# A change to a kernel

A Trainium2 kernel in raw Bass. Each change is traced through the code before it is run; then its result is given, and at the end why.

## The inputs

From the reference program:

~~~python
D_MODEL = 1024
BATCH = 1
SEQ = 256
DEPTH = 1
N_MIXERS = 3
CONF_CONV_WIDTH = 31
POOL_WINDOWS = (2, 4, 8, 16)
POOL_GROUPS = len(POOL_WINDOWS)
POOL_GROUP_DIM = D_MODEL // POOL_GROUPS
SHORT_CONV_WIDTH = 3
FFN_CONV_WIDTH = 3
D_FF = 2816
RMS_EPS = 1e-6
LN_EPS = 1e-5
N_A = (DEPTH + N_MIXERS - 1) // N_MIXERS
N_B = (DEPTH + N_MIXERS - 2) // N_MIXERS
N_C = (DEPTH + N_MIXERS - 3) // N_MIXERS
DEPTH_2 = 2
CHUNK = 64
N_MEM = 256
HEAD_DIM = 64
MIX_WIDTH = (D_MODEL * 3) // 4
N_MIX_HEADS = MIX_WIDTH // HEAD_DIM
MEM_WIDTH = D_MODEL - MIX_WIDTH
N_MEM_HEADS = MEM_WIDTH // HEAD_DIM
DECAY_LORA = 64
AAA_LORA = 64
GATE_LORA = 128
Q_BLOCK = 128
N_MIXERS_2 = 2
N_RWKV = (DEPTH_2 + 1) // 2
N_SB = DEPTH_2 // 2
ALPHA = (2 * DEPTH_2) ** 0.25
BETA = (8 * DEPTH_2) ** -0.25
LNX_EPS = 64e-5
RWKV_SHIFT = 3 * MIX_WIDTH + DECAY_LORA + AAA_LORA + GATE_LORA
RWKV_IN = RWKV_SHIFT + MEM_WIDTH
SB_IN = 3 * MIX_WIDTH + MEM_WIDTH
_drawn_inputs = setup_inputs
def setup_inputs(seed=0):
    out = dict(first_inputs(seed))
    for name, value in second_inputs(seed + 1).items():
        if name != "x":
            out[name + "_2"] = value
    return out
def setup_inputs(seed=0):
    import zlib
    import numpy as np
    out = dict(_drawn_inputs(seed))
    spreads = {}
    factors = {'norm_pre_mix': 3.3,
     'norm_post_mix': 3.123,
     'norm_post_ffn': 3.879,
     'a_pw1_b': 7.69,
     'a_dw_b': 4.049,
     'a_ln_g': 2.985,
     'a_ln_b': 8.0,
     'a_pw2_b': 5.195,
     'f_dw_b': 6.976,
     'rwkv_w_up_2': 8.0,
     'rwkv_k_k_2': 4.919,
     'rwkv_k_a_2': 2.982,
     'rwkv_lnx_g_2': 8.0,
     'rwkv_lnx_b_2': 8.0}
    for name, (base, spread) in spreads.items():
        noise = np.random.default_rng([zlib.crc32(name.encode()), seed]).standard_normal(out[name].shape)
        drawn = base * np.exp(spread * noise) if base else spread * noise
        out[name] = __import__('jax').numpy.asarray(drawn.astype(out[name].dtype))
    for name, factor in factors.items():
        out[name] = (out[name] * factor).astype(out[name].dtype)
    return out
~~~

## The kernel

This version passes the check below. Parts that the changes do not touch are left out, as marked.

~~~python
import math
from contextlib import ExitStack
import concourse.bass as bass
from concourse import mybir
F32 = mybir.dt.float32
F32R = mybir.dt.float32r
ALU = mybir.AluOpType
ACT = mybir.ActivationFunctionType
AX_X = mybir.AxisListType.X
P = 128
SEQ, D, DFF = 256, 1024, 2816
NT = SEQ // P
KD = D // P
# ... lines 14 to 16 left out
TAPS = 32
# ... lines 18 to 20 left out
HD = 64
# ... lines 22 to 27 left out
MOD_COLS = 256
# ... lines 29 to 38 left out
ACH, BCH = 2048, 1024
# ... lines 40 to 64 left out
class Ring:
    def __init__(self, raw, parts, sems, chunks):
        self.raw, self.parts, self.chunks = raw, parts, chunks
        self.loaded, self.hi_done, self.lo_done, self.used = sems
# ... lines 69 to 73 left out
    def load(self, sp, g):
        if g >= len(self.chunks):
            return
        if g >= 2:
            sp.wait_ge(self.lo_done, g - 1)
# ... lines 79 to 87 left out
    def split_lo(self, dve, g):
        dve.wait_ge(self.hi_done, g + 1)
        w = slice(0, self.width[g])
        dve.tensor_tensor(self.parts[:, g % 2, 1, w], self.raw[:, g % 2, w], self.parts[:, g % 2, 0, w].bitcast(F32),
                          ALU.subtract).then_inc(self.lo_done, 1)
    def wait_split(self, pe, g):
        pe.wait_ge(self.lo_done, g + 1)
    def wait_used(self, eng, g):
        eng.wait_ge(self.used, g + 1)
    def part(self, g, which, lo, hi):
        return self.parts[:, g % 2, which, lo:hi]
# ... lines 99 to 120 left out
    ring_a, ring_b, first = [], [], {}
# ... lines 122 to 164 left out
def build_program(nc, A, out):
    with ExitStack() as ctx:
# ... lines 167 to 172 left out
        a_raw, a_parts = sb("a_raw", [P, 2, ACH]), sb("a_parts", [P, 2, 2, ACH], F32R)
        b_raw, b_parts = sb("b_raw", [P, 2, BCH]), sb("b_parts", [P, 2, 2, BCH], F32R)
        x_all = sb("x_tok", [P, NT, D + 2])
        x_tok = x_all[:, :, 0:D]
        actT = sb("actT", [P, 2, KD, SEQ], F32R)
# ... lines 178 to 193 left out
        ps = ctx.enter_context(nc.psum_tensor("ps", [P, 8, 512], F32))
        def carve(*shapes, limit=arena_words):
            at, got = 0, []
            for shape in shapes:
# ... lines 198 to 201 left out
                elif len(shape) == 3:
                    ap = ap.rearrange("p (a b c) -> p a b c", a=shape[0], b=shape[1])
                got.append(ap)
                at += n
            assert at <= limit, (at, limit)
            return got
# ... lines 208 to 215 left out
        ring_a = Ring(a_raw, a_parts, ([sem("a_loaded0"), sem("a_loaded1")], sem("a_hi_done"), sem("a_lo_done"),
# ... lines 217 to 219 left out
        dve_steps, act_steps, pool_steps = Steps(sem("dve_steps")), Steps(sem("act_steps")), Steps(sem("pool_steps"))
# ... lines 221 to 227 left out
        low_ready, high_ready, token_turned, token_hi, token_lo = (
            [sem(f"{n}{t}") for t in range(NT)]
            for n in ("low_ready", "high_ready", "token_turned", "token_hi", "token_lo"))
# ... lines 231 to 246 left out
        HALF = [slice(0, 512), slice(512, D)]
# ... lines 248 to 282 left out
        def keep_busy(pe, n):
            for _ in range(n):
                pe.matmul(ps[:, 1, 0:P], ident[:], ident[:], start=True, stop=True)
        def turn_tokens(pe, i, t):
            for h, ready in enumerate((low_ready[t], high_ready[t])):
                pe.wait_ge(ready, i + 1)
                for k in range(4 * h, 4 * h + 4):
                    ins = pe.transpose(turned_at(i, t, k), x_tok[:, t, k * P:(k + 1) * P], ident[:])
                ins.then_inc(token_turned[t], 1)
        def token_view(yb, t):
            return yb[:, t].rearrange("p (k n) -> p k n", k=KD)
        def tokens_act(act, i, t, yb, norm):
            act.wait_ge(token_turned[t], 2 * i + 2)
            w, src = slice(t * P, (t + 1) * P), token_view(yb, t)
            for k in range(4, KD):
                ins = act.activation(src[:, k], turned_tok[:, t, k], ACT.Identity, bias=col("ln_b", norm * KD + k),
                                     scale=col("ln_g", norm * KD + k))
            act_steps.step(act, ins)
# ... lines 301 to 306 stand in the diff
                for c in range(2 * n, 2 * n + 2):
                    ins = dve.tensor_scalar(token_view(yb, t)[:, c], turned_tok[:, t, c],
# ... lines 309 to 316 stand in the diff
                                  ALU.subtract).then_inc(token_lo[t], 1)
            src = token_view(yb, t)[:, 4:KD]
            dve.wait_ge(token_hi[t], i + 2)
            dve.tensor_tensor(actT[:, 1, 4:KD, w], src, actT[:, 0, 4:KD, w].bitcast(F32),
                              ALU.subtract).then_inc(token_lo[t], 1)
        def wait_tokens(pe, k, i):
            if k == 0:
                pe.wait_ge(token_lo[0], 2 * i + 3)
                pe.wait_ge(token_lo[1], 3 * i + 1)
            elif k == 2:
                pe.wait_ge(token_lo[1], 3 * i + 2)
            elif k == 4:
                pe.wait_ge(token_lo[1], 3 * i + 3)
        def input_products(pe, out_gate, out_up, weights):
            outs = (out_gate, out_up)
            pe.wait_ge(input_hi, 2 * NT)
            pe.wait_ge(gate_lo, 1)
            for n, parts in ((0, (0, 1)), (1, (0,)), (1, (1,))):
                if n == 1:
                    pe.wait_ge(ring_a.hi_done if parts == (0,) else ring_a.lo_done, sec["ffn"] + 1)
                for k in range(KD):
                    for s in parts:
                        pe.matmul(outs[n], weights(n, k)[s], actT[:, 0, k], start=k == 0 and s == 0, stop=False)
            for h in range(2):
                pe.wait_ge(input_lo, h + 1)
                for k in range(4 * h, 4 * h + 4):
                    for n, out_ in enumerate(outs):
                        ins = pe.matmul(out_, weights(n, k)[0], actT[:, 1, k], start=False, stop=k == KD - 1)
            return ins
# ... lines 346 to 353 stand in the diff
                elif k == 4:
# ... lines 355 to 374 stand in the diff
                                     actT[:, 0, ks, FIRST].bitcast(F32), ALU.subtract)
        def norm_act_side(act, i, yb, scale, norm):
            block_root(act, i, 0, scale)
            block_high(act, i, 0, yb)
            act_steps.step(act, first_affine(act, i, yb, norm, range(6),
                                             lambda o, x, g, b: act.activation(o, x, ACT.Identity, bias=b, scale=g)))
            act.activation(actT[:, 0, ACT_COLS, FIRST], token_view(yb, 0)[:, ACT_COLS], ACT.Copy)\
                .then_inc(token_hi[0], 1)
            block_root(act, i, 1, scale)
            block_high(act, i, 1, yb)
        def norm_dve_side(dve, i, yb, scale, norm, end):
# ... lines 386 to 390 left out
            dve_steps.step(dve, first_affine(dve, i, yb, norm, range(6, KD),
                                             lambda o, x, g, b: dve.tensor_scalar(o, x, g, b, ALU.mult, ALU.add)))
            dve_steps.mark(dve.tensor_copy(actT[:, 0, DVE_COLS, FIRST], token_view(yb, 0)[:, DVE_COLS]))
            block_sum(dve, i, 1, 1, yb, scale, end)
# ... lines 395 to 401 stand in the diff
                act.wait_ge(token_turned[1], h + 1)
                act.activation(actT[:, 0, ks, SECOND], turned_tok[:, 1, ks], ACT.Copy).then_inc(token_hi[1], 1)
        def whole_dve(dve):
            for h, ks in enumerate(QUADS):
                dve.wait_ge(token_hi[1], h + 1)
                dve.tensor_tensor(actT[:, 1, ks, SECOND], turned_tok[:, 1, ks], actT[:, 0, ks, SECOND].bitcast(F32),
                                  ALU.subtract).then_inc(token_lo[1], 2 - h)
        def take_tokens(i, yb, norm):
            def on_act(act):
                if norm is None:
# ... lines 412 to 414 left out
            def on_dve(dve):
                if norm is None:
# ... lines 417 to 422 left out
        def first_block():
# ... lines 424 to 437 left out
            quad = [slice(q * QUAD, (q + 1) * QUAD) for q in range(4)]
# ... lines 439 to 493 left out
            def mod_post(pe, u):
# ... lines 495 to 497 left out
                for s, i in enumerate(unit_chunks(u)):
# ... lines 499 to 502 left out
                    else:
                        c = u - 12
                        out_ = ps[:, 7, MOD_COLS:512] if u < 12 else \
                            ps[:, 6 + c // 2, (c % 2) * MOD_COLS:(c % 2 + 1) * MOD_COLS]
                        ins = pe.matmul(out_, sel, modp[:, i % 2], start=True, stop=True)
                ins.then_inc(mod_posted, 1)
            def mod_columns(dve, u):
# ... lines 510 to 512 left out
                pair = slice(k, k + 2)
# ... lines 514 to 520 left out
            def mod_gate(dve, u):
                c = slice((u - 8) * MOD_COLS, (u - 7) * MOD_COLS)
# ... lines 523 to 535 left out
            with nc.Block() as block:
# ... lines 537 to 580 left out
                def _(pool):
# ... lines 582 to 605 left out
                    for j in range(KD):
                        if j == 0:
                            pool.wait_ge(ring_a.lo_done, g_cols + 1)
                        if j >= 2:
                            pool.wait_ge(conv_pe, j - 1)
                        weights = cols("a_dw_t", TAPS * KD)[:, j * TAPS:(j + 1) * TAPS]
# ... lines 612 to 907 left out
                def _(dve):
# ... lines 909 to 911 left out
                    def pw2_lo(c, h):
                        g, half = g_pw2 + c, slice(h * D, (h + 1) * D)
                        dve.wait_ge(ring_a.hi_done if h else w2_hi, g + 1 if h else c + 1)
                        dve.tensor_tensor(ring_a.parts[:, g % 2, 1, half], ring_a.raw[:, g % 2, half],
                                          ring_a.parts[:, g % 2, 0, half].bitcast(F32), ALU.subtract)\
                           .then_inc(ring_a.lo_done if h else w2_lo, 1)
# ... lines 918 to 932 left out
                    for u in range(4):
# ... lines 934 to 938 left out
                        if u == 3:
                            last_low(1).then_inc(ring_a.lo_done, 1)
# ... lines 941 to 1071 left out
        def ffn_stage(name, conv, norm, hand, next_a, next_b, take):
# ... lines 1073 to 1075 left out
            got, got_norm = take[2:4] if take is not None else (None, None)
            ga, gb = sec[name], sec[name, "B"]
            sa, sb_ = ga, gb
# ... lines 1079 to 1101 left out
            def _(sp):
                if conv:
                    load_row(sp, 0, A["norm_post_ffn"][0])
                elif got_norm is not None:
                    sp.wait_ge(stat_out[0], got + 1)
                    load_row(sp, 0, norm_row("g", got_norm))
                    load_row(sp, 1, norm_row("b", got_norm))
                src = FFN_SOURCES[name]
                with sp.Fori(1, BODY) as j:
                    for q in range(2):
                        sp.wait_ge(ring_a.lo_done, j * 2 + (sa + q - 1))
                        for half in range(2):
                            sp.dma_start(a_raw[:, q, half * BCH:(half + 1) * BCH].rearrange("p (k n) -> p k n", k=KD),
                                         src[half][:, :, bass.ds(j * 256 + q * P, P)])\
                                .then_inc(ring_a.loaded[q], 16)
                        sp.wait_ge(ring_b.lo_done, j * 2 + (sb_ + q - 1))
# ... lines 1118 to 1123 left out
                if last:
# ... lines 1125 to 1127 left out
                    for t in range(NT):
                        for n, ready in enumerate((low_ready[t], high_ready[t])):
# ... lines 1130 to 1134 left out
            def split_a(act, dve, q, j):
                if act is not None:
                    act.wait_ge(ring_a.loaded[q], j * 32 + (la[q] + 32))
                    act.wait_ge(ring_a.used, count(sa, q, j, 2))
                    act.activation(a_parts[:, q, 0], a_raw[:, q], ACT.Copy).then_inc(ring_a.hi_done, 1)
                else:
                    dve.wait_ge(ring_a.hi_done, count(sa, q, j))
                    dve.tensor_tensor(a_parts[:, q, 1], a_raw[:, q], a_parts[:, q, 0].bitcast(F32),
                                      ALU.subtract).then_inc(ring_a.lo_done, 1)
            def split_b(act, lo, q, j):
                if act is not None:
                    act.wait_ge(ring_b.loaded[q], j * 16 + (lb[q] + 16))
                    if isinstance(j, int) and j == BODY - 1:
                        act.wait_ge(ring_a.used, sa + NF)
# ... lines 1149 to 1151 left out
                else:
                    lo.wait_ge(ring_b.hi_done, count(sb_, q, j))
                    lo.tensor_tensor(b_of(q, j)[:, 1], b_raw[:, q], b_of(q, j)[:, 0].bitcast(F32),
                                     ALU.subtract).then_inc(ring_b.lo_done, 1)
            def first_splits(act, dve):
                if act is not None:
                    if conv:
                        act.activation(a_parts[:, 0, 0, BCH:], a_raw[:, 0, BCH:], ACT.Copy).then_inc(ring_a.hi_done, 1)
# ... lines 1160 to 1162 left out
                else:
                    if conv:
                        dve.wait_ge(ring_a.hi_done, ga + 1)
                        dve.tensor_tensor(a_parts[:, 0, 1, BCH:], a_raw[:, 0, BCH:], a_parts[:, 0, 0, BCH:].bitcast(F32),
                                          ALU.subtract).then_inc(ring_a.lo_done, 1)
                        for h in range(2):
                            ks = slice(4 * h, 4 * h + 4)
                            dve.tensor_tensor(actT[:, 1, ks], input_T[0][:, ks], actT[:, 0, ks].bitcast(F32),
                                              ALU.subtract).then_inc(input_lo, 1)
                    if conv or got_norm is not None:
                        dve.wait_ge(ring_a.hi_done, ga + 2)
                        for half, sem_ in ((slice(0, BCH), half_lo), (slice(BCH, ACH), ring_a.lo_done)):
                            dve.tensor_tensor(a_parts[:, 1, 1, half], a_raw[:, 1, half], a_parts[:, 1, 0, half].bitcast(F32),
# ... lines 1176 to 1181 left out
            def tile_in(act, q, j):
                first = isinstance(j, int) and j == 0
                act.wait_ge(ring_a.used, j * 2 + (sa + q + 1))
                if not first:
                    act.wait_ge(h_done, j * 2 + (h0 + q - 1))
                gate, up = ps[:, 4 + q, 0:SEQ], up_of(q, j)
                if conv:
                    for buf, src, half in ((cg, gate, 0), (cu, up, NF)):
# ... lines 1190 to 1193 left out
                else:
                    act.activation(cg[:, q], gate, ACT.Silu).then_inc(gated, 1)
# ... lines 1196 to 1206 left out
            def tile_conv(dve, q, j):
                n = f0 + per * q
                gate, up = ps[:, 4 + q, 0:SEQ], up_of(q, j)
                dve.wait_ge(conv_in, j * 2 + (c0 + q + 1))
                for back in (1, 2):
                    for buf, src, half in ((cg, gate, 0), (cu, up, NF)):
# ... lines 1213 to 1224 left out
            def tile_gate(dve, q, j):
                n = f0 + per * q + (2 if conv else 0)
                up = cu[:, q] if conv else up_of(q, j)
# ... lines 1228 to 1233 left out
                dve.wait_ge(f_step, j * (2 * per) + (n + 2))
                dve.tensor_tensor(h_of(q, j)[:, 1], hf[:, q], h_of(q, j)[:, 0].bitcast(F32),
                                  ALU.subtract).then_inc(h_done, 1)
            def kicked(q, j):
# ... lines 1238 to 1251 stand in the diff
                halves = (conv or got_norm is not None) and first and q == 1
                if halves:
                    pe.wait_ge(half_lo, half_at)
                else:
                    pe.wait_ge(ring_a.lo_done, j * 2 + (sa + q + 1))
                if not first and conv:
                    pe.wait_ge(conv_done, j * 2 + (c0 + q - 1))
                elif not first:
                    pe.wait_ge(h_done, j * 2 + (h0 + q - 1))
                order = range(KD)
                for n in range(2):
                    if halves and n == 1:
                        pe.wait_ge(ring_a.lo_done, sa + 2)
                    for k in order:
                        if first and q == 0 and n == 0 and take is not None:
                            wait_tokens(pe, k, got)
                        w = [a_parts[:, q, s, n * BCH + k * P:n * BCH + (k + 1) * P] for s in range(2)]
# ... lines 1269 to 1274 left out
            def down_wait(pe, q, j):
                pe.wait_ge(ring_b.lo_done, j * 2 + (sb_ + q + 1))
                pe.wait_ge(h_done, j * 2 + (h0 + q + 1))
            def down_pe(pe, q, j, start, stop):
                down_wait(pe, q, j)
                for t in range(NT):
                    for n in range(2):
                        ins = down_block(pe, q, j, t, n, start, stop)
# ... lines 1283 to 1291 stand in the diff
                    up_pe(pe, 0, 0)
                up_pe(pe, 1, 0)
                down_pe(pe, 0, 0, True, False)
                with pe.Fori(1, BODY - 2) as j:
# ... lines 1296 to 1313 left out
                for (t, n), tile in early + late:
# ... lines 1315 to 1317 left out
                    if (t, n) == BLOCKS[3] and tile == tiles[2] and not last and not conv:
                        turn_tokens(pe, hand, 0)
# ... lines 1320 to 1322 left out
                    elif tile == tiles[-1]:
                        ins.then_inc(acc_done, 1)
                if conv:
                    turn_tokens(pe, hand, 0)
                if not last:
                    keep_busy(pe, 6 if conv else 14)
            @block.scalar
            def _(act):
                if take is not None:
                    take[0](act)
# ... lines 1333 to 1341 left out
                with act.Fori(1, BODY - 2 if conv else BODY - 1) as j:
# ... lines 1343 to 1370 left out
                if conv:
# ... lines 1372 to 1386 left out
                    act.activation(actT[:, 0, :, FIRST], turned_tok[:, 0], ACT.Copy).then_inc(token_hi[0], 1)
                elif last:
# ... lines 1389 to 1393 left out
            def _(pool):
                if conv:
                    pool.wait_ge(ring_a.lo_done, ga + 2)
                    ring_b.split_lo(pool, gb)
                    ring_b.split_lo(pool, gb + 1)
                    with pool.Fori(1, BODY - 1) as j:
                        split_b(None, pool, 0, j)
                        split_b(None, pool, 1, j)
            @block.vector
            def _(dve):
                if take is not None:
# ... lines 1405 to 1411 stand in the diff
                    dve_steps.step(dve, dve.tensor_tensor(gate_f[:], gate_f[:], rows[:, 0], ALU.mult))
                def residual(op, slot, j):
                    w = bass.ds(j * RES_STEP + -RES_STEP, RES_STEP)
                    row = rows_all[:, slot, w].unsqueeze(1).to_broadcast([P, NT, RES_STEP])
                    return dve.tensor_tensor(x_all[:, :, w], x_all[:, :, w], row, op)
                def tiles_dve(j):
                    split_a(None, dve, 0, j)
                    tile_dve(dve, 1, j - 1)
                    if not conv:
                        split_b(None, dve, 0, j)
                    if got_norm is not None:
                        residual(ALU.mult, 0, j).then_inc(res_scaled, 1)
                    split_a(None, dve, 1, j)
                    tile_dve(dve, 0, j)
                    if not conv:
                        split_b(None, dve, 1, j)
                    if got_norm is not None:
                        dve.wait_ge(res_scaled, j + r0)
# ... lines 1430 to 1436 stand in the diff
                    tile_conv(dve, 1, BODY - 2)
                    split_a(None, dve, 1, BODY - 1)
                    tile_gate(dve, 1, BODY - 2)
                    tile_dve(dve, 0, BODY - 1)
                    dve.wait_ge(ring_b.lo_done, sb_ + NF - 2)
# ... lines 1442 to 1455 left out
                if conv:
# ... lines 1457 to 1464 left out
                    def updated(t):
                        dve.wait_ge(std_out[t], 1)
                        dve_steps.step(dve, dve.reciprocal(stats[:, t, 10:11], stats[:, t, 9:10]))
                        for n, ready in enumerate((low_ready[t], high_ready[t])):
# ... lines 1469 to 1474 left out
                    dve.wait_ge(token_hi[0], 1)
                    dve.tensor_tensor(actT[:, 1, :, FIRST], turned_tok[:, 0], actT[:, 0, :, FIRST].bitcast(F32),
                                      ALU.subtract).then_inc(token_lo[0], 3)
                elif last:
                    dve.wait_ge(res_done, r0 + BODY - 2)
                    dve.wait_ge(rows_loaded, own_rows_at)
                    for t in range(NT):
# ... lines 1482 to 1490 left out
                        for n, ready in enumerate((low_ready[t], high_ready[t])):
                            dve.scalar_tensor_tensor(x_tok[:, t, HALF[n]], yb[:, t, HALF[n]], stats[:, t, 14:15],
                                                     rows[:, 1, HALF[n]], ALU.mult, ALU.add).then_inc(ready, 1)
                else:
                    if got_norm is not None:
# ... lines 1496 to 1499 left out
        def ffn_views(gate, up_w, down):
            g, u = (w.rearrange("(k p) n -> p k n", p=P) for w in (gate, up_w))
            return g, u, down.rearrange("(i p) n -> i p n", p=P)
        FFN_SOURCES = {"ffn": ffn_views(A["f_up_w"][0][:, 0:DFF], A["f_up_w"][0][:, DFF:2 * DFF], A["f_down_w"][0])}
        for i in range(2):
            for f in ("ffn1", "ffn2"):
                FFN_SOURCES[f, i] = ffn_views(*(A[f"{f}_w_{n}_2"][i] for n in ("gate", "up", "down")))
# ... lines 1507 to 1514 left out
        def mem_scores_pe(pe, mqT):
            pe.wait_ge(mem_act.sem, mem_act.at("queries"))
            for h in range(NMH):
                r = slice((h % 2) * HD, (h % 2) * HD + HD)
# ... lines 1519 to 1572 left out
        def rwkv_stages(take):
# ... lines 1574 to 1589 left out
            g0 = sec["rwkv_in"]
            got = take[2]
# ... lines 1592 to 1604 left out
            def chunk_bank(c):
                return ps[:, c % 4, :].rearrange("p (n t) -> p n t", n=2)
# ... lines 1607 to 1612 left out
            def _(sp):
                for g in range(g0 + 2, g0 + 12 + 2):
                    ring_a.load(sp, g)
                    if g == g0 + 2:
# ... lines 1617 to 1620 left out
            def _(pool):
# ... lines 1622 to 1624 left out
                pool.wait_ge(token_hi[0], got + 1)
# ... lines 1626 to 1628 left out
                pool.wait_ge(token_lo[1], 3 * got + 3)
# ... lines 1630 to 1645 left out
                for h in range(2):
                    r = slice(h * HD, (h + 1) * HD)
# ... lines 1648 to 1651 left out
            def _(pe):
                def project(c):
                    order = range(KD)
                    ring_a.wait_split(pe, g0 + c)
                    if c >= 4:
# ... lines 1657 to 1664 stand in the diff
                            w = [ring_a.part(g0 + c, s, k * width + n * P, k * width + n * P + P) for s in range(2)]
                            ins = mm3(pe, chunk_bank(c)[:, n], w, [actT[:, s, k] for s in range(2)],
                                      k == order[0], k == order[-1])
                    ins.then_inc(ring_a.used, 1)
                def low_rank(r, name):
# ... lines 1670 to 1675 stand in the diff
                project(1)
                project(2)
                pe.wait_ge(lora_loaded, 48)
                pe.wait_ge(norm_act.sem, norm_act.at("low"))
                low_rank(slice(0, HD), "decay")
                project(3)
                pe.wait_ge(norm_act.sem, norm_act.at("decay"))
                low_rank(slice(HD, P), "rate")
# ... lines 1684 to 1714 left out
            def _(act):
                def take_out(c):
                    ring_a.wait_used(act, g0 + c)
                    if c == queries:
                        act.activation(mqT, chunk_bank(c), ACT.Copy, scale=HD ** -0.5)\
                           .then_inc(mem_act.up("queries"), 1)
                    for n, m in enumerate(RWKV_TILES[c]):
                        act.activation(z[:, m], chunk_bank(c)[:, n], ACT.Copy, scale=one_minus_mu[:, m:m + 1])\
                           .then_inc(act_out.up(("z", m)), 1)
                def next_hi(c):
                    ring_a.split_hi(act, g0 + c)
# ... lines 1726 to 1730 left out
                take[0](act)
# ... lines 1732 to 1785 left out
            def _(dve):
                def mix(c):
                    for n, m in enumerate(RWKV_TILES[c]):
                        dve.wait_ge(act_out.sem, act_out.at(("z", RWKV_TILES[c][-1])))
                        src = chunk_bank(c)[:, n, 0:SEQ - 1]
                        dve.scalar_tensor_tensor(z[:, m, 1:SEQ], src, col("mu", m), z[:, m, 1:SEQ],
                                                 ALU.mult, ALU.add).then_inc(dve_out.up(("z", m)), 1)
                def next_lo(c):
                    ring_a.split_lo(dve, g0 + c)
                take[1](dve)
# ... lines 1796 to 1866 left out
        def rwkv_core(R, K, V, Q, BB, BON, CUM, KK, lowg, g_up, w_end, level_mask, pair_mask, below, upto, ident2,
# ... lines 1868 to 1902 left out
            def bank(b):
                return ps[:, b, 0:H6 * HD].rearrange("p (m t) -> p m t", m=H6)
# ... lines 1905 to 1970 left out
            def split_lo(dve, c):
                dve.wait_ge(ring_a.hi_done, gw + c + 1)
                dve.tensor_tensor(parts_of(c, 1), a_raw[:, (gw + c) % 2], parts_of(c, 0).bitcast(F32),
                                  ALU.subtract).then_inc(ring_a.lo_done, 1)
# ... lines 1975 to 1984 left out
            def _(pe):
# ... lines 1986 to 2010 left out
                def one_side(p, b, lhs, rhs, l, odd):
                    for mm in range(H6):
                        out_ = packed_bank(b)[:, mm * HD // 2:(mm + 1) * HD // 2]
# ... lines 2014 to 2017 left out
                for T in range(NT):
# ... lines 2019 to 2022 left out
                        pe.wait_ge(dve_out.sem, dve_out.at((("S", 1), 0)))
# ... lines 2024 to 2079 left out
                    for c in range(2):
                        for mm in range(H6):
                            for p in range(2):
                                if not last_chunk(T, c):
                                    pe.matmul(bank(2 + 2 * c)[half[p], mm], Kt[half[c], head(mm, p)],
                                              Vt[half[c], head(mm, p)], start=mm == 0, stop=False,
                                              skip_group_check=True)
# ... lines 2087 to 2091 left out
                    for c in range(2):
                        if not first_chunk(T, c):
                            pe.wait_ge(act_out.sem, act_out.at(("U0", T, 1)))
                            pe.wait_ge(dve_out.sem, dve_out.at((("S", 0), T) if c else (("S", 1), T - 1)))
# ... lines 2096 to 2108 left out
                        if not last_chunk(T, c):
# ... lines 2110 to 2113 left out
                            for mm in range(H6):
                                for p in range(2):
                                    ins = pe.matmul(bank(2 + 2 * c)[half[p], mm], Bt[half[c], head(mm, p)],
                                                    U[half[c], p, mm], start=False, stop=True,
                                                    skip_group_check=True)
# ... lines 2119 to 2154 left out
            def _(act):
# ... lines 2156 to 2174 left out
                for T in range(NT):
                    for p in range(2):
# ... lines 2177 to 2179 left out
                        act.activation(LT[:, p], bank(p), ACT.Copy).then_inc(act_out.up(("LT", T, p)), 1)
                    token_side(T, 0)
                    for l in LV:
                        for p in range(2):
                            act.wait_ge(pe_out.sem, pe_out.at((("Z", l), T, p)))
                            act.activation(Z[:, p], bank(p), ACT.Copy).then_inc(act_out.up((("Z", l), T, p)), 1)
# ... lines 2186 to 2202 left out
                    for c in range(2):
                        act.wait_ge(pe_out.sem, pe_out.at(("A1", T, c)))
                        act.activation(A1[:, c], bank(c), ACT.Copy).then_inc(act_out.up(("A1", T, c)), 1)
                    for p in range(2):
                        act.wait_ge(pe_out.sem, pe_out.at(("U0", T, p)))
                        act.activation(U[:, p], bank(6 + p), ACT.Copy).then_inc(act_out.up(("U0", T, p)), 1)
# ... lines 2209 to 2256 left out
            def _(dve):
# ... lines 2258 to 2275 left out
                def gated(ms, T, ln, gate, y, yg):
# ... lines 2277 to 2279 left out
                    dve.wait_ge(act_out.sem, act_out.at(gate))
# ... lines 2281 to 2293 left out
                for T in range(NT):
# ... lines 2295 to 2313 left out
                    for l in LV:
# ... lines 2315 to 2326 left out
                        elif T and l == 1:
                            norm_centre(0)
                        elif T and l == 2:
                            norm_var(0)
                        elif T and l == 3:
                            norm_scale(0)
                    if T:
                        gated(slice(0, MT6), 0, ("ln", 0), ("G", 0), ("y", 0), ("yg", 0))
                    for p in range(2):
                        for name, b, dst in (("Lrk", 2, M0), ("Lrb", 4, M1)):
                            dve.wait_ge(pe_out.sem, pe_out.at((name, T, p)))
                            dve.tensor_tensor(dst[:, p], bank(b + p), bmask(upto), ALU.mult)\
                                .then_inc(dve_out.up((name, T, p)), 1)
                    split_lo(dve, 1 + T)
                    if T:
                        mix_lo(slice(0, MT6), 0, ("hi", 0), ("lo", 0))
                    for c in range(2):
                        rc = half[c]
                        if not first_chunk(T, c):
                            dve.wait_ge(act_out.sem, act_out.at(("U0", T, 1)))
                            for p in range(2):
                                dve.wait_ge(pe_out.sem, pe_out.at((("U", c), T, p)))
                                dve.tensor_tensor(U[rc, p], U[rc, p], bank(6 + p)[rc], ALU.add)\
                                    .then_inc(dve_out.up((("U", c), T, p)), 1)
                        if not last_chunk(T, c):
                            dve.wait_ge(pe_out.sem, pe_out.at((("S", c), T)))
                            w = w_end[:, :, 2 * T + c:2 * T + c + 1].to_broadcast([P, H6, HD])
                            if first_chunk(T, c):
                                ins = dve.tensor_tensor(S, bank(2), w, ALU.mult)
                            else:
                                dve.tensor_tensor(S, S, bank(2 + 2 * c), ALU.add)\
# ... lines 2358 to 2362 left out
                    for p in range(2):
                        dve.wait_ge(pe_out.sem, pe_out.at(("O", T, p)))
                        dve.tensor_tensor(O[:, :, p], O[:, :, p], bank(3 + 2 * p), ALU.add)\
# ... lines 2366 to 2374 left out
                tri = [slice(TRI * g, TRI * g + TRI) for g in range(2)]
# ... lines 2376 to 2385 left out
        def stick_stages(take, hand, got_norm):
# ... lines 2387 to 2393 left out
            g0, gw = sec["sb_in"], sec["w_out", 1]
            got, norm = take[2], 3 + 1
# ... lines 2396 to 2398 left out
            bank = lambda c: (c - 1) % 2 if c else 4
# ... lines 2400 to 2412 left out
            def parts_of(c, s):
                return b_parts[:, s].rearrange("p a n -> p (a n)") if c == 2 else a_parts[:, (gw + c) % 2, s]
            @block.sync
            def _(sp):
                for g in range(g0 + 2, gw + 4 + 2):
                    ring_a.load(sp, g)
                    if g == gw:
                        load_row(sp, 0, norm_row("g", got_norm))
                        load_row(sp, 1, norm_row("b", got_norm))
            @block.gpsimd
            def _(pool):
                pool.wait_ge(token_hi[0], got + 1)
# ... lines 2425 to 2436 left out
                        ins = pool.tensor_tensor(d, d, before.unsqueeze(1).to_broadcast([P, 2, P]), ALU.mult)
                    ins.then_inc(pool_out.up(("sg", m)), 1)
            @block.tensor
            def _(pe):
# ... lines 2441 to 2448 stand in the diff
                        if c in v_at:
                            w = [ring_a.part(g, s, k * 256, k * 256 + 256) for s in range(2)]
                            ins = mm3(pe, out_, [actT[:, s, k, n * P:(n + 1) * P] for s in range(2)], w,
                                      k == first, k == last_k)
                        else:
                            w = [ring_a.part(g, s, k * 256 + n * P, k * 256 + n * P + P) for s in range(2)]
                            ins = mm3(pe, out_, w, [actT[:, s, k] for s in range(2)], k == first, k == last_k)
                    return ins
                def scores(m):
# ... lines 2458 to 2460 left out
                    for p in range(2):
                        r = slice(p * HD, p * HD + HD)
# ... lines 2463 to 2465 left out
                def turn(m):
# ... lines 2467 to 2469 left out
                    elif m >= 2:
# ... lines 2471 to 2476 left out
                def mixed(m):
                    pe.wait_ge(act_out.sem, act_out.at(("attT", m)))
                    pe.wait_ge(act_out.sem, act_out.at(("in", v_at[m // 2])))
                    for p in range(2):
                        r, h = slice(p * HD, p * HD + HD), 2 * m + p
# ... lines 2482 to 2487 left out
                def between(c):
                    if c == 1:
                        mem_scores_pe(pe, mqT)
                    elif c == 4:
                        mem_out_pe(pe, probsT)
                    elif c == 5:
                        turn(0)
                    elif c == 6:
                        turn(1)
                        mixed(0)
                    elif c == 7:
                        turn(2)
                        mixed(1)
                    elif c == 8:
                        turn(3)
                        scores(4)
                    elif c == 9:
                        mixed(2)
                def behind(c):
# ... lines 2507 to 2509 left out
                    elif c == 4:
                        scores(1)
                    elif c == 5:
                        scores(2)
                    elif c == 6:
                        scores(3)
                    elif c == 8:
                        scores(5)
# ... lines 2518 to 2523 stand in the diff
                    ring_a.wait_split(pe, g0 + c)
                    if c >= 3:
                        pe.wait_ge(act_out.sem, act_out.at(("in", c - 2)))
                    project(c, 0)
# ... lines 2528 to 2554 left out
                turn_tokens(pe, hand, 0)
                down_chunk(pe, parts_of, 3, *BLOCKS[3]).then_inc(ring_a.used, 1)
                keep_busy(pe, 14)
            @block.scalar
            def _(act):
                def take_in(c):
                    ring_a.wait_used(act, g0 + c)
                    i = STICK_CHUNKS[c]
                    src = ps[:, bank(c), :].rearrange("p (n t) -> p n t", n=2)
# ... lines 2564 to 2592 left out
                take[0](act)
                for c in range(1, 11):
                    ring_a.split_hi(act, g0 + c)
                    if c == 3:
                        mem_exp_act(act, probs)
                    elif c == 5:
# ... lines 2599 to 2602 left out
                    elif c == 6:
                        sigmoids(1)
                        turned_in(0)
                    elif c == 7:
# ... lines 2607 to 2609 left out
                    elif c == 8:
# ... lines 2611 to 2613 left out
                    elif c == 9:
                        turned_in(3)
                        sigmoids(4)
                    elif c == 10:
                        sigmoids(5)
                        out_in(2)
                        ring_a.wait_used(act, g0 + 9)
# ... lines 2621 to 2638 left out
            def _(dve):
# ... lines 2640 to 2675 left out
                def split_lo(c):
                    dve.wait_ge(ring_a.hi_done, gw + c + 1)
                    dve.tensor_tensor(parts_of(c, 1), a_raw[:, (gw + c) % 2], parts_of(c, 0).bitcast(F32),
                                      ALU.subtract).then_inc(ring_a.lo_done, 1)
# ... lines 2680 to 2708 left out
        with nc.Block() as block:
            take = ffn_stage("ffn", True, None, 0, sec["ffn1", 0], sec[("ffn1", 0), "B"], None)
            take = ffn_stage(("ffn1", 0), False, 0, 1, sec["rwkv_in"], sec[("ffn2", 0), "B"], take)
            prepared = rwkv_stages(take)
        with nc.Block() as block:
            take = rwkv_core(*prepared, 2, 0)
            take = ffn_stage(("ffn2", 0), False, 2, 3, sec["ffn1", 1], sec[("ffn1", 1), "B"], take)
            take = ffn_stage(("ffn1", 1), False, 3, 4, sec["sb_in"], sec[("ffn2", 1), "B"], take)
            take = stick_stages(take, 5, 3)
# ... lines 2718 to 2749 left out
~~~

## The check

Each version is built for the chip and then run in the instruction-level simulator with its race detector on. The run must end, and the outputs must be finite and agree with the reference within bounds. A version can fail by a data race, a semaphore race, a deadlock, NaN or inf, wrong values, a read of memory that it has not written, or a refusal by the build. The simulator fills memory that was never written with NaN and refuses most reads of bytes that still belong to an earlier tile.

## Change 1, to the kernel above

~~~diff
--- before.py
+++ after.py
@@ -301,6 +301,8 @@
             act.activation(actT[:, 0, 4:KD, w], src[:, 4:KD], ACT.Copy).then_inc(token_hi[t], 1)
         def tokens_dve(dve, i, t, yb, norm):
             w = slice(t * P, (t + 1) * P)
+            dve.wait_ge(token_hi[0], i + 1)
+            first_lo(dve, yb, ACT_COLS).then_inc(token_lo[0], 1)
             dve.wait_ge(token_turned[t], 2 * i + 1)
             pairs = (slice(0, 2), slice(2, 4))
             for n, pair in enumerate(pairs):
@@ -309,8 +311,6 @@
                                             col("ln_g", norm * KD + c), col("ln_b", norm * KD + c), ALU.mult, ALU.add)
                 dve_steps.step(dve, ins)
                 dve.tensor_copy(actT[:, 0, pair, w], token_view(yb, t)[:, pair]).then_inc(pair_hi, 1)
-            dve.wait_ge(token_hi[0], i + 1)
-            first_lo(dve, yb, ACT_COLS).then_inc(token_lo[0], 1)
             for n, pair in enumerate(pairs):
                 dve.wait_ge(pair_hi, 2 * i + n - 1)
                 dve.tensor_tensor(actT[:, 1, pair, w], token_view(yb, t)[:, pair], actT[:, 0, pair, w].bitcast(F32),
@@ -346,8 +346,6 @@
         def first_products(pe, i, outs, weights):
             for k in range(KD):
                 if k == 0:
-                    pe.wait_ge(token_hi[0], i + 1)
-                    pe.wait_ge(token_lo[0], 2 * i + 2)
                     pe.wait_ge(pair_hi, 2 * i - 1)
                 elif k == 2:
                     pe.wait_ge(pair_hi, 2 * i)
@@ -355,20 +353,30 @@
                     pe.wait_ge(token_hi[1], i + 2)
                 for n, out_ in enumerate(outs):
                     w = weights(n, k)
-                    pe.matmul(out_, w[0], actT[:, 0, k], start=k == 0, stop=False)
-                    pe.matmul(out_, w[1], actT[:, 0, k], start=False, stop=False)
+                    for part in w:
+                        pe.matmul(out_[:, SECOND], part, actT[:, 0, k, SECOND], start=False, stop=False,
+                                  skip_group_check=True)
             for k in range(KD):
                 wait_tokens(pe, k, i)
                 for n, out_ in enumerate(outs):
-                    ins = pe.matmul(out_, weights(n, k)[0], actT[:, 1, k], start=False, stop=k == KD - 1)
+                    ins = pe.matmul(out_, weights(n, k)[0], actT[:, 1, k], start=False, stop=k == KD - 1,
+                                    skip_group_check=True)
             return ins
+        def first_ahead(pe, i, n, out_, weights):
+            for k in range(KD):
+                if k == 0:
+                    pe.wait_ge(token_hi[0], i + 1)
+                    pe.wait_ge(token_lo[0], 2 * i + 2)
+                for s, part in enumerate(weights(n, k)):
+                    pe.matmul(out_[:, FIRST], part, actT[:, 0, k, FIRST], start=k == 0 and s == 0, stop=False,
+                              skip_group_check=True)
         def first_affine(eng, i, yb, norm, ks, scaled):
             eng.wait_ge(token_turned[0], 2 * i + 2)
             for k in ks:
                 ins = scaled(token_view(yb, 0)[:, k], turned_at(i, 0, k), col("ln_g", norm * KD + k),
                              col("ln_b", norm * KD + k))
             return ins
-        FIRST = slice(0, P)
+        FIRST, SECOND = slice(0, P), slice(P, 2 * P)
         ACT_COLS, DVE_COLS = slice(0, 6), slice(6, KD)
         def first_lo(dve, yb, ks):
             return dve.tensor_tensor(actT[:, 1, ks, FIRST], token_view(yb, 0)[:, ks],
@@ -395,7 +403,6 @@
             block_stat(dve, 1)
             first_lo(dve, yb, DVE_COLS).then_inc(token_lo[0], 1)
             block_low(dve, i, 1, yb)
-        SECOND = slice(P, 2 * P)
         QUADS = (slice(0, 4), slice(4, KD))
         def whole_act(act):
             for h, ks in enumerate(QUADS):
@@ -1238,14 +1245,14 @@
                 return (conv or got_norm is not None) and q == 0 and isinstance(j, int) and j == 0
             def up_of(q, j):
                 return ps[:, 1, SEQ:2 * SEQ] if kicked(q, j) else ps[:, 4 + q, SEQ:2 * SEQ]
+            first_outs = [ps[:, 4, 0:SEQ], up_of(0, 0)]
+            def first_weights(n, k):
+                return [a_parts[:, 0, s, n * BCH + k * P:n * BCH + (k + 1) * P] for s in range(2)]
             def up_first(pe):
-                gate, up = ps[:, 4, 0:SEQ], up_of(0, 0)
-                weights = lambda n, k: [a_parts[:, 0, s, n * BCH + k * P:n * BCH + (k + 1) * P] for s in range(2)]
                 if conv:
-                    ins = input_products(pe, gate, up, weights)
+                    ins = input_products(pe, *first_outs, first_weights)
                 else:
-                    pe.wait_ge(ring_a.lo_done, sa + 1)
-                    ins = first_products(pe, got, [gate, up], weights)
+                    ins = first_products(pe, got, first_outs, first_weights)
                 ins.then_inc(ring_a.used, 1)
             def up_pe(pe, q, j):
                 first = isinstance(j, int) and j == 0
@@ -1283,9 +1290,14 @@
                 ins.then_inc(ring_b.used, 1)
             @block.tensor
             def _(pe):
-                if take is not None:
+                if take is not None and got_norm is not None:
+                    pe.wait_ge(ring_a.lo_done, sa + 1)
+                    first_ahead(pe, got, 0, first_outs[0], first_weights)
                     turn_tokens(pe, got, 1)
-                    keep_busy(pe, 4 if got_norm is not None else 5)
+                    first_ahead(pe, got, 1, first_outs[1], first_weights)
+                elif take is not None:
+                    turn_tokens(pe, got, 1)
+                    keep_busy(pe, 5)
                 if kicked(0, 0):
                     up_first(pe)
                 else:
@@ -1405,7 +1417,7 @@
                     take[1](dve)
                 first_splits(None, dve)
                 tile_dve(dve, 0, 0)
-                if conv:
+                def gate_sum():
                     dve.wait_ge(rows_loaded, rows_at)
                     two = ps[:, 6:8, :].rearrange("p b n -> p (b n)")
                     dve_steps.step(dve, dve.tensor_tensor(gate_f[:], two, gate_f[:], ALU.add))
@@ -1430,7 +1442,10 @@
                         residual(ALU.add, 1, j).then_inc(res_done, 1)
                 if got_norm is not None:
                     dve.wait_ge(rows_loaded, rows_at)
-                with dve.Fori(1, BODY - 1) as j:
+                if conv:
+                    tiles_dve(1)
+                    gate_sum()
+                with dve.Fori(2 if conv else 1, BODY - 1) as j:
                     tiles_dve(j)
                 split_a(None, dve, 0, BODY - 1)
                 if conv:
@@ -1657,8 +1672,7 @@
                         wait_read(pe, c - 4)
                     width = 256 if c >= 2 else P
                     if c == 0:
-                        first_products(pe, got, [chunk_bank(c)[:, 0]], lambda n, k: [
-                            ring_a.part(g0, s, k * P, k * P + P) for s in range(2)]).then_inc(ring_a.used, 1)
+                        first_products(pe, got, [chunk_bank(c)[:, 0]], first_weights).then_inc(ring_a.used, 1)
                         return
                     for n in range(width // P):
                         for k in order:
@@ -1670,6 +1684,10 @@
                     for m in range(MT6):
                         ins = pe.matmul(sum_of[m], lora[r, m * P:(m + 1) * P], low[r], start=True, stop=True)
                     ins.then_inc(norm_pe.up(name), 1)
+                def first_weights(n, k):
+                    return [ring_a.part(g0, s, k * P, k * P + P) for s in range(2)]
+                ring_a.wait_split(pe, g0)
+                first_ahead(pe, got, 0, chunk_bank(0)[:, 0], first_weights)
                 turn_tokens(pe, got, 1)
                 keep_busy(pe, 4)
                 project(0)
@@ -2441,8 +2459,7 @@
                 def project(c, n):
                     g = g0 + c
                     if c == 0 and n == 0:
-                        return first_products(pe, got, [ps[:, bank(c), 0:SEQ]], lambda n, k: [
-                            ring_a.part(g, s, k * 256, k * 256 + P) for s in range(2)])
+                        return first_products(pe, got, [ps[:, bank(c), 0:SEQ]], first_weights)
                     for k in range(KD):
                         out_ = ps[:, bank(c), n * SEQ:(n + 1) * SEQ]
                         first, last_k = 0, KD - 1
@@ -2518,6 +2535,10 @@
                     elif c == 9:
                         mixed(3)
                         turn(4)
+                def first_weights(n, k):
+                    return [ring_a.part(g0, s, k * 256, k * 256 + P) for s in range(2)]
+                ring_a.wait_split(pe, g0)
+                first_ahead(pe, got, 0, ps[:, bank(0), 0:SEQ], first_weights)
                 turn_tokens(pe, got, 1)
                 keep_busy(pe, 4)
                 for c in range(10):
~~~

### Trace

1. The hunks, in order.
 - `tokens_dve`: the `token_hi[0]` wait and `first_lo(dve, yb, ACT_COLS)` (+1 on `token_lo[0]`) move in front of the `token_turned[t]` wait.
 - `first_products`: loses the `token_hi[0]` and `token_lo[0]` waits. Its high products cover only columns 128:256 (`SECOND`), all with `start=False`.
 - `first_ahead` is new: the high products on columns 0:128, with `start` at `k == 0 and s == 0`.
 - `SECOND` is defined next to `FIRST`, and the old definition is removed.
 - `ffn_stage`: `first_outs` (bank 4 columns 0:256; bank 1 columns 256:512 when kicked) and `first_weights` become shared names.
 - ffn PE head: ring wait, ahead n=0, turn token 1, ahead n=1, no `keep_busy`. The stage with no norm keeps its old order.
 - conv DVE: `gate_sum` (banks 6 and 7, `gate_f`) moves behind a peeled `tiles_dve(1)`, and the loop starts at 2.
 - rwkv and stick PE: `wait_split(g0)` and `first_ahead` (bank 0, bank 4) come before `turn_tokens`.

2. Do the names resolve? `FIRST` is assigned after `first_ahead` is defined but before any stage calls it. `whole_act` still finds `SECOND`. In rwkv, `project` closes over `first_weights`, which is defined before `project(0)` runs. In stick the definition also precedes the loop over c. `first_outs` calls `up_of(0, 0)` after `up_of` and `kicked` exist. This closes.

3. `token_lo[0]` by number. The conv stage gives 3 (`then_inc(token_lo[0], 3)`). For i=1, `norm_dve_side` adds 1 for `DVE_COLS` (4) and `tokens_dve` adds 1 for `ACT_COLS` (5). `first_ahead` waits for 2i+2 = 4, and `wait_tokens` waits for 2i+3 = 5. For i=2 the waits are 6 and 7, against 5+1 and 5+2; for i=4 they are 10 and 11. Both increments come from DVE in the same order as before. `token_hi[0]` is 1 after conv and 2 after i=1, against the wait i+1 = 2. These close.

4. Is each high column written before `first_ahead` reads it? Columns k=0..5 of `FIRST` come from the ACT Copy that increments `token_hi[0]`. Columns k=6,7 come from the DVE `tensor_copy` into `DVE_COLS`, and `first_lo(dve, yb, DVE_COLS)` follows and raises `token_lo[0]` to 2i+2. That subtraction reads the copy, whose completion is marked on `dve_steps`; the wait for the mark lies in lines not printed, and this path is unchanged. Both waits stand at k=0. For `SECOND`, k=0,1 need `pair_hi` 2i-1, k=2,3 need 2i, and k>=4 need `token_hi[1]` i+2, all kept.

5. Can PE, now stopped before `turn_tokens(pe, got, 1)`, deadlock? `token_hi[0]` needs ACT's affine, which needs `token_turned[0]` at 2i+2, supplied by `turn_tokens(pe, hand, 0)` in the previous stage. ACT increments `token_hi[0]` before `block_root(act, i, 1, scale)` and `block_high(act, i, 1, yb)`. DVE increments `token_lo[0]` before `block_low(dve, i, 1, yb)`. Neither waits for token 1 to be turned.
 In `tokens_dve` the new first wait is on `token_hi[0]`, which ACT also gives early. No cycle.

6. The ring wait is also earlier: `pe.wait_ge(ring_a.lo_done, sa + 1)`. Who supplies chunk 0? In a non-conv ffn stage the DVE `first_splits` after `take[1](dve)` waits for `ga + 2` and splits slot 1 only, so chunk 0 is split before it. The printed part of `tokens_dve` has no ring split, and `norm_dve_side` receives `end` in `block_sum`, before `block_low`. Stick's ACT loop starts at c=1 after the take, which agrees for the high part. The exact split lines of chunk 0 for rwkv and stick are left out. What is printed shows none behind `token_turned[1]`.

7. `has_written`. In bank 4, `first_ahead` at k=0, s=0 uses `start`. By the Trainium skill's PSUM page this clears the bits of the whole 2 KiB bank in the written quadrants and sets those of columns 0:128. Columns 128:256 stay clear.
 In `first_products` the first part at k=0 overwrites there, and the second part and later k accumulate. The low products over 256 columns find all bits set. The sum has the same 24 product terms per column: 8 × (2 high + 1 low).
 Up in bank 1: `out_[:, FIRST]` is columns 256:384 and `SECOND` is 384:512, so the reasoning is the same.

8. Does anything clear those bits between the two halves? `keep_busy` writes `ps[:, 1, 0:P]` with `start=True`, which would clear bank 1. In the ffn path it is removed, and `first_ahead` n=1 comes after the turn with nothing between it and `up_first`. In rwkv the open group is in bank 0 and in stick `bank(0)` is 4, so `keep_busy(pe, 4)` touches neither.
 `turn_tokens` writes `turned_at(i, 1, k)`, whose banks are in a line left out. Before the change, ACT could still read token 1's k>=4 while PE wrote the gate at k=0, held only by `pair_hi`. Such reads and writes in one bank would be an unordered conflict in a version that passes. Token 1's turned columns 4..7 are therefore outside the output banks. For columns 0 and 1 the printed lines leave the bank open.

9. Are the output banks free before token 1 has been normalised? Previously `low_ready[1]` and `high_ready[1]` stood in front; now only token 0's completion does. The risk is an accumulator of token 1 in bank 4 (ffn, stick) or bank 0 (rwkv). Tiles use banks 4 and 5 for gate and up while the ffn accumulates, so bank 4 is no ffn accumulator.
 `keep_busy` writes bank 1 before token 1 is normalised and after token 0 was turned, so bank 1 may serve token 0 but not token 1. A kicked up-product in bank 1 only at j=0, before the first down product, fits accumulators in banks 0..3 with 0 and 1 for token 0. The bank map itself is left out, so bank 0 rests on this inference. If token 0's turned columns share an output bank, their affine reads ended before step 4's two waits.

10. Early `first_lo` on `ACT_COLS`: it writes `actT[:, 1, 0:6, FIRST]` and reads `yb` and the high part, both behind `token_hi[0]`. Old PE readers of this half of `actT` belong to products finished before token 0's `block_sum`, and `DVE_COLS` of the same half was already written at this time. This closes.

11. The conv loop. The old trips were j=1..BODY-2; now j=1 is peeled and the loop runs 2..BODY-2. `tiles_dve(1)` calls `tile_dve(dve, 1, 0)`, and `kicked(1, 0)` is false because q is 1, so `up_of` gives bank 5 as before. `residual` is skipped because `got_norm` is None. The counts `j * 2 + ...` hold for integers, as in `tile_dve(dve, 0, 0)`.

12. `gate_sum` is later. Could PE overwrite banks 6 and 7 first? Already before the change, `down_pe(pe, 0, 0, True, False)` needed only `h_done` from `tile_dve(dve, 0, 0)`, which came before the sum. A start there into 6 or 7 would have been unordered already. Later writers of these banks wait for `low_ready`, which comes from `updated`, after the sum. `gate_f` and `rows[:, 0]` have no printed reader in the tiles. Both `dve_steps` instructions keep their relative order.

13. Weighing. No printed wait lacks its increment and no cycle appears. The riskiest new access is the early start into bank 0 or 4 before token 1 is normalised. For bank 4, `ps[:, 4 + q, 0:SEQ]` as tile storage closes it; for bank 0 the place of `keep_busy` and the kicked bank point to token 0's accumulator. If this fails it would be a data race. The forecast is a pass.

Verdict before the run: it passes the check (chance of passing: 82 in 100).

### Result

The version passed the check.

## Why change 1 passed

A near version failed with a data race:

~~~text
PsumBankConflict: PSUM bank conflict (core 0): PE WRITE(ps) and the earlier DVE READ(ps) both use PSUM bank 0, partitions 0-31, and nothing orders them: the earlier instruction is DVE instruction #499 and engine PE is only synchronized with DVE instructions through #495.
[cut]
~~~

From that version to this one:

~~~diff
--- before.py
+++ after.py
@@ -367,5 +367,4 @@
                 if k == 0:
                     pe.wait_ge(token_hi[0], i + 1)
-                elif k == 6:
                     pe.wait_ge(token_lo[0], 2 * i + 2)
                 for s, part in enumerate(weights(n, k)):
~~~

The riskiest access is the first write of `first_ahead`, made before token 1 is turned. In the rwkv stage it goes to `chunk_bank(0)`, which is `ps[:, c % 4, :]` with c = 0, so bank 0.

What keeps it right is `pe.wait_ge(token_lo[0], 2 * i + 2)` at k == 0. For i = 1 that is 4: 3 from the conv stage, plus 1 from `first_lo(dve, yb, DVE_COLS)`. DVE makes that increment after the affine of columns 6 and 7, the copy, `block_sum(dve, i, 1, 1, yb, scale, end)` and `block_stat(dve, 1)`. The wait therefore covers their PSUM reads as well as the operand data.

The near version held this wait back to `elif k == 6:`. Of the two waits, products k = 0 to 5 then followed only `token_hi[0]`, an ACT increment; the ring wait before `first_ahead` covers the split of the weights, not these reads. The message fits: PE writes bank 0, DVE read #499 is earlier, and PE is synchronized only through #495. The writer is likely the rwkv call. Whether #499 is the affine of `turned_at(i, 0, k)` or a read in `block_sum` is not shown.

The deciding rule, from the message and the PSUM skill page, is that two engines must be ordered per bank and 32-partition quadrant, even at different columns. The simulator pass does not show a clean run on the chip; that is not run.

The trace in hindsight. The forecast was right. Step 4 names the deciding wait but treats it mainly as data readiness; step 9 adds, as a conditional, that the affine reads end before it.

Step 9 is false in "now only token 0's completion does": the increment to 2i+2 also follows `block_sum(dve, i, 1, 1, yb, scale, end)` and `block_stat(dve, 1)`, both for token 1. Step 12 is false in "needed only `h_done`": `down_wait` also waits for `ring_b.lo_done`. In the conv stage Pool gives that increment, so it does not order PE behind the sum and the argument stands.

Step 9 inferred the bank map from `keep_busy`. Steps 4, 6, 8, 10 and 12 also lean on left-out lines: the copy's mark, the chunk 0 split, the turned banks, old `actT` readers and the bank 6 and 7 writers. The pass settles these doubts for the simulated schedule; the near run confirms that DVE reads bank 0 around this point.

To carry over. When PE products are moved ahead of a transpose or a normalisation, check for each output bank which engine still reads it and which wait before the first write covers that read. A wait that seems to guard only the later operand columns may also be what frees the bank.
